# A change to a kernel

A Trainium2 kernel in raw Bass. Each change is traced through the code before it is run; then its result is given, and at the end why.

## The inputs

From the reference program:

~~~python
D_MODEL = 1024
BATCH = 1
SEQ = 256
DEPTH = 1
CHUNK = 64
CONV_WIDTH = 512
CONV_GROUPS = 8
CONV_TAPS = 3
N_HEADS = 8
HEAD_DIM = 64
ATTN_WIDTH = N_HEADS * HEAD_DIM
D_FF = 4 * D_MODEL
Q_BLOCK = 128
N_MOD = 6
EPS = 1e-6
IN_COLS = 3 * CONV_WIDTH + 3 * ATTN_WIDTH + 2 * D_MODEL
CONV_CH = 256
CONV_WIDTH_2 = 31
N_Q_HEADS = 12
N_KV_HEADS = 4
Q_PER_KV = N_Q_HEADS // N_KV_HEADS
NSA_WIDTH = N_Q_HEADS * HEAD_DIM
MIX_WIDTH = CONV_CH + NSA_WIDTH
KV_WIDTH = N_KV_HEADS * HEAD_DIM
CMP_LEN = 32
CMP_STRIDE = 16
CMP_HIDDEN = 256
SEL_BLOCK = 64
SEL_TOPK = 8
WINDOW = 512
Q_BLOCK_2 = 64
N_BRANCH = 3
FORCED_BONUS = 1000.0
D_FF_2 = -(-8 * D_MODEL // (3 * 256)) * 256
IN_COLS_2 = 2 * CONV_CH + NSA_WIDTH + 6 * KV_WIDTH + N_BRANCH * N_Q_HEADS
_drawn_inputs = setup_inputs
def setup_inputs(seed=0):
    out = dict(first_inputs(seed))
    for name, value in second_inputs(seed + 1).items():
        if name != "x":
            out[name + "_2"] = value
    return out
def setup_inputs(seed=0):
    import zlib
    import numpy as np
    out = dict(_drawn_inputs(seed))
    spreads = {}
    factors = {'b_ada': 3.136,
     'conv_b_2': 8.0,
     'conv_ln_g_2': 3.736,
     'conv_ln_b_2': 26.869,
     'cmp_k_pe_2': 48.864,
     'cmp_v_pe_2': 3.433}
    for name, (base, spread) in spreads.items():
        noise = np.random.default_rng([zlib.crc32(name.encode()), seed]).standard_normal(out[name].shape)
        drawn = base * np.exp(spread * noise) if base else spread * noise
        out[name] = jnp.asarray(drawn.astype(out[name].dtype))
    for name, factor in factors.items():
        out[name] = (out[name] * factor).astype(out[name].dtype)
    return out
~~~

## The kernel

This version passes the check below. Parts that the changes do not touch are left out, as marked.

~~~python
import math
import numpy as np
import concourse.bass as bass
from concourse import mybir
ALU = mybir.AluOpType
ACT = mybir.ActivationFunctionType
AX = mybir.AxisListType
F32 = mybir.dt.float32
F32R = mybir.dt.float32r
I32 = mybir.dt.int32
P = 128
CHUNK_COLS = 256
CHUNK_TILES = 8
N_RAW = 4
N_SPLIT = 3
# ... lines 16 to 31 left out
        self.engine = engine
        self.passed = {}
    def wait_ge(self, semaphore, value):
        if self.passed.get(id(semaphore), 0) < value:
            self.passed[id(semaphore)] = value
            self.engine.wait_ge(semaphore, value)
class BankPlan:
    def __init__(self):
        self.bank = {}
# ... lines 41 to 44 left out
    def use(self, key, semaphore, value):
        self.pos += 1
        b = self.ring[self.pos % len(self.ring)]
        self.bank[key] = b
        self.free[key] = self.last.get(b)
        self.last[b] = (semaphore, value)
def build(nc, a, out):
    T, D = a["x"].shape[1], a["x"].shape[2]
    TT, DT = T // P, D // P
# ... lines 54 to 56 left out
    HD = 64
    ATTN = a["w_proj_attn"].shape[1]
    HEADS = ATTN // HD
    FF = a["w_mlp_in"].shape[2]
# ... lines 61 to 76 left out
    FT, FT2 = FF // P, FF2 // P
    SUMS = 3
    from contextlib import ExitStack
    fixed = ExitStack()
    with fixed:
        def sem(name):
            return fixed.enter_context(nc.semaphore(name))
        def alloc(stack, name, shape, dt=F32):
            return stack.enter_context(nc.sbuf_tensor(name, shape, dt))
        bank = [fixed.enter_context(nc.psum_tensor(f"bank{i}", [P, 512], F32)) for i in range(8)]
        raw = [alloc(fixed, f"raw{i}", [P, CHUNK_TILES * CHUNK_COLS]) for i in range(N_RAW)]
        w_hi = [alloc(fixed, f"w_hi{i}", [P, CHUNK_TILES * CHUNK_COLS], F32R) for i in range(N_SPLIT)]
        w_lo = [alloc(fixed, f"w_lo{i}", [P, CHUNK_TILES * CHUNK_COLS], F32R) for i in range(N_SPLIT)]
        singles = alloc(fixed, "singles", [P, 8])
        eps, scratch1, mean_of, rstd_out = (singles[:, 0:1], singles[:, 1:2], singles[:, 2:3], singles[:, 4:4 + TT])
        rms_col = alloc(fixed, "rms_col", [P, 3, TT])
# ... lines 93 to 99 left out
        x_T = alloc(fixed, "x_T", [P, DT, T])
        act_hi = alloc(fixed, "act_hi", [P, DT, T], F32R)
        act_lo = alloc(fixed, "act_lo", [P, DT, T], F32R)
        wide = [alloc(fixed, f"wide{i}", [P, DT, T]) for i in range(3)]
        squares = wide[2]
# ... lines 105 to 183 left out
        with ExitStack() as own:
            ffn_hi = alloc(own, "ffn_hi", [P, DT, T], F32R)
            ffn_lo = alloc(own, "ffn_lo", [P, DT, T], F32R)
            hidden2_hi = alloc(own, "hidden2_hi", [P, FT2, T], F32R)
            hidden2_lo = alloc(own, "hidden2_lo", [P, FT2, T], F32R)
# ... lines 189 to 208 left out
        def cols(name, first, n):
            part, at = row_at[name]
            return col_tile[part][:, at + first:at + first + n]
# ... lines 212 to 266 left out
        product_of = {}
# ... lines 268 to 283 left out
        DOWN = len(product_at)
        for s in columns(w("w_down_2")):
            plan_product(s)
        N_PRODUCTS = len(product_at)
        DOWN_PARTS = (N_PRODUCTS - DOWN) // (DT // 2)
# ... lines 289 to 291 left out
        def tiles_of(p):
            source = plan[product_at[p]][2]
            return source.shape[0] // P, source.shape[1]
        def raw_view(i):
            source = plan[i][2]
            kt, n_cols = source.shape[0] // P, source.shape[1]
# ... lines 298 to 301 left out
        hi_split, lo_split, lo_split_pool = sem("hi_split"), sem("lo_split"), sem("lo_split_pool")
        product_done, compressed = sem("product_done"), sem("compressed")
# ... lines 304 to 307 left out
        sums_done, rms_set, rstd_set = sem("sums_done"), sem("rms_set"), sem("rstd_set")
# ... lines 309 to 322 left out
        col_summed, col_rms, col_rstd, rstd_spread = (
            sem(n) for n in ("col_summed", "col_rms", "col_rstd", "rstd_spread"))
# ... lines 325 to 344 left out
            sem(n) for n in ("s2_turned", "prob_copied", "s2_attended", "heads2_copied"))
        heads2_added, heads2_hi, heads2_lo = sem("heads2_added"), sem("heads2_hi"), sem("heads2_lo")
        out2_added = sem("out2_added")
        gate_scaled, gate_silu, gate_pool, gate_up, hid2_hi, hid2_lo = (
# ... lines 349 to 354 stand in the diff
        POOL_LOW = (OUT2, OUT2 + 1)
        def low_ready(p):
            if p in POOL_LOW:
                return lo_split_pool, POOL_LOW.index(p) + 1
            return lo_split, p + 1 - sum(o < p for o in POOL_LOW)
        squared_by = (5, 9, 13)
        ready_h1 = [((tiles_hi, k + 1), (tiles_lo, k + 1)) for k in range(DT)]
# ... lines 362 to 370 left out
        ready_hid2 = [((hid2_hi, k // 2 + 1), (hid2_lo, k // 2 + 1)) for k in range(FT2)]
# ... lines 372 to 377 left out
        banks = BankPlan()
# ... lines 379 to 398 left out
        banks.ring = [b for b in range(8) if b != SUMS]
# ... lines 400 to 426 left out
        banks.ring = [0, 1]
        for h in range(QH + 3):
            for stage in head_stages.get(h, ()):
                if stage.startswith("out"):
                    banks.use(stage, heads2_added, int(stage[3:]) + 1)
                elif stage in stage_free:
                    banks.use(stage, *stage_free[stage])
                if stage == "values":
                    banks.use("repeated", vc_set, 2)
            if h < len(in2_heads) and not in2_heads[h].startswith("w1"):
                banks.use(in2_heads[h], *in2_free[in2_heads[h]])
        banks.use(f"out{QH // 2 - 1}", heads2_added, QH // 2)
# ... lines 439 to 443 left out
        banks.last[O2_BANK] = (heads2_copied, QH // 2)
        banks.ring = [b for b in range(8) if b != SUMS]
        for i in range(DT // 2):
            banks.use(OUT2 + i, out2_added, i + 1)
        for i in range(FT2 // 2):
            banks.use(("gate", i), gate_scaled, i + 1)
            banks.use(("up", i), gate_up, i + 1)
        OUT_BANKS = {(0, 0): 4, (1, 0): 5, (0, 1): 6, (1, 1): 7}
# ... lines 452 to 457 stand in the diff
        EXT_I, ROWS_SET, TABLES, K_ROWS, Q_BASE = 2, 10, 18, 22, 23
        def sync_program(e):
            sp = Program(e)
            for at, source in rows[0]:
                e.dma_start(row_tile[0][at:at + source.shape[0], :], source).then_inc(rows_landed[0], 16)
            for i, (kind, n, source) in enumerate(plan):
                if i >= N_RAW:
# ... lines 465 to 469 left out
                    else:
                        sp.wait_ge(*low_ready(m))
                e.dma_start(raw_view(i), source.rearrange("(k p) c -> p k c", p=P)).then_inc(raw_landed[i % N_RAW], 16)
            for part in range(2):
                sp.wait_ge(out_set_dve, part + 1)
                e.dma_start(out[0, 0:P, part * 4 * P:(part + 1) * 4 * P],
                            x_nat[:, 0, part * 4 * P:(part + 1) * 4 * P]).then_inc(stored, 16)
            sp.wait_ge(stored, 16 * 2 * TT)
        def tensor_program(e):
            pe = Program(e)
            def start_bank(key):
# ... lines 481 to 487 stand in the diff
                wl = w_lo[slot][:, 0:kt * n_cols].rearrange("p (k c) -> p k c", k=kt)
# ... lines 489 to 494 stand in the diff
                                pe.wait_ge(*ready[k0 + k][0])
                            elif n == 1:
                                pe.wait_ge(*ready[k0 + k][1])
                            else:
                                pe.wait_ge(*low_ready(p))
                        if tokens_first:
# ... lines 501 to 515 stand in the diff
                    passes(p + 1, o1, hi, lo, ready, k, 0, True, True)
            def transpose_rows(group):
                b = start_bank(f"rows{group}")
                first, n = rows[group][0][0], sum(s.shape[0] for _, s in rows[group])
# ... lines 520 to 523 left out
            def modulation_sum(v):
# ... lines 525 to 527 left out
                for k in range(DT):
                    i = e.matmul(o[:, k:k + 1], acc[:, k * P:(k + 1) * P], ones[:, 0:1], start=True, stop=True,
                                 skip_group_check=True)
                i.then_inc(mod_summed, 1)
            def sum_tiles(tiles, first, last, ready):
                pe.wait_ge(*ready)
                for n, k in enumerate(tiles):
                    i = e.matmul(bank[SUMS][:, 0:T], ones[:], squares[:, k, :], start=first and n == 0,
                                 stop=last and n == len(tiles) - 1, skip_group_check=True)
                if last:
                    i.then_inc(sums_done, 1)
            def sum_columns(i, n, ready=None):
                pe.wait_ge(consts, 3)
                if ready is not None:
                    pe.wait_ge(*ready)
                else:
# ... lines 544 to 551 stand in the diff
                for _ in range(n):
                    e.matmul(o[:, 0:P], ident[:], ident[:], start=True, stop=True, skip_group_check=True)
            def spread_rstd(n):
                b = start_bank(("rstd", n))
                pe.wait_ge(col_rstd, n + 1)
                for tt in range(TT):
                    t = e.matmul(b[:, tt * P:(tt + 1) * P], turned_rstd[:, n, tt:tt + 1].to_broadcast([P, P]), ident[:],
                                 start=tt == 0, stop=tt == TT - 1, skip_group_check=True)
# ... lines 560 to 562 left out
            for i in range(DT // 2):
                b = start_bank(("x", i))
                for j in range(2):
                    for tt in range(TT):
                        t = e.transpose(b[:, j * T + tt * P:j * T + (tt + 1) * P],
                                        x_nat[:, tt, (2 * i + j) * P:(2 * i + j + 1) * P], ident[:])
# ... lines 569 to 577 stand in the diff
                if h >= 2:
                    pe.wait_ge(stick_beta, h)
                for first, last, keys in ((0, P, P), (P, T, T)):
                    for half in range(2):
                        own_ = slice(half * HD, (half + 1) * HD)
                        at = 0 if first == 0 else P
                        t = e.matmul(bank[S_BANKS[half]][:, at:at + keys], q_T[own_, h // 2, first:last],
                                     k_T[own_, h // 2, 0:keys], start=True, stop=True, skip_group_check=True)
# ... lines 586 to 594 left out
            def stick_output(h):
# ... lines 596 to 599 left out
                for tt in range(TT):
                    for half in range(2):
                        o = bank[O_BANK][half * HD:(half + 1) * HD, :]
                        v_ = v_nat[:, tt, (h + half) * HD:(h + half + 1) * HD]
                        w_ = weight_T[(h + half) % len(weight_T)]
                        t = e.matmul(o[:, tt * P:T], v_, w_[:, 2 * tt * P:(2 + tt) * P], start=tt == 0, stop=tt == TT - 1,
                                     skip_group_check=True)
                        if tt == TT - 1:
                            t.then_inc(stick_out, 1)
            for p, (name, i) in enumerate(in1_order):
                step = p - 6
                if 0 <= step < HEADS and step % 2 == 0:
                    stick_scores(step)
                if 1 <= step <= HEADS:
# ... lines 614 to 620 stand in the diff
                for p in range(first, first + PROJ):
                    kt, n_cols = tiles_of(p)
                    wh = w_hi[p % N_SPLIT][:].rearrange("p (k c) -> p k c", k=kt)
                    wl = w_lo[p % N_SPLIT][:].rearrange("p (k c) -> p k c", k=kt)
                    for j in range(PROJ_BANKS):
                        o = start_bank((first, (p - first) * PROJ_BANKS + j))
                        for k in range(kt):
                            for m in range(CHUNK_COLS // P):
                                cut = slice(j * CHUNK_COLS + m * P, j * CHUNK_COLS + (m + 1) * P)
                                for n, (wp, ap) in enumerate(((wh, hi), (wh, lo), (wl, hi))):
                                    if n == 0:
                                        pe.wait_ge(hi_split, p + 1)
                                        pe.wait_ge(*ready[k][0])
                                    elif n == 1:
                                        pe.wait_ge(*ready[k][1])
                                    else:
                                        pe.wait_ge(*low_ready(p))
                                    t = e.matmul(o[:, m * T:(m + 1) * T], wp[:, k, cut], ap[:, k, :],
                                                 start=k == 0 and m == 0 and n == 0, stop=k == kt - 1 and n == 2,
                                                 skip_group_check=True)
                        if j < PROJ_BANKS - 1:
                            t.then_inc(proj_part, 1)
                    t.then_inc(product_done, 1)
# ... lines 644 to 654 left out
            o, o1 = start_bank(MLP1), start_bank(MLP1 + 1)
            keep_busy(8, o)
            pe.wait_ge(col_rms, 1)
            for i in range(DT // 2):
                sum_columns(i, 1)
                keep_busy(1, o)
            spread_rstd(1)
            keep_busy(5, o)
            two_products(MLP1, o, o1, act_hi, act_lo, ready_h2)
            for p in range(MLP1 + 2, MLP2):
                product(p, start_bank(p), act_hi, act_lo, ready_h2)
                if p == GATE2_SUM_AFTER:
                    modulation_sum(GATE2)
            PARTS = FT // CHUNK_TILES
            for i in range(DT // 2):
                o = start_bank(("mlp_out", i))
                for r in range(PARTS):
                    product(MLP2 + i * PARTS + r, o, hidden_hi, hidden_lo, ready_hid, k0=r * CHUNK_TILES,
                            start=(r == 0), stop=(r == PARTS - 1))
                if i >= 2:
                    if i == 2:
                        pe.wait_ge(col_rms, 2)
# ... lines 677 to 685 stand in the diff
            for name in in2_first[2:]:
                product(product_of[name], start_bank(name), *act2, tokens_first=(name == "g"))
                if name == in2_first[2]:
                    b = start_bank("rstd")
# ... lines 690 to 693 left out
            def turn(h):
                pe.wait_ge(probs_dve, 2 * h + 2)
                for br, blocks in enumerate(PROB_BLOCKS):
# ... lines 697 to 701 left out
                    for i, at in enumerate(blocks):
                        t = e.transpose(b[:, i * P:(i + 1) * P], score[h % IN_FLIGHT][:, at * P:(at + 1) * P], ident[:])
                    t.then_inc(s2_turned, 1)
            def scores(h):
# ... lines 706 to 711 left out
                for tt, (mask, keys) in enumerate(((mask4[:, 0:2 * P], P), (mask4[:, P:4 * P], T))):
# ... lines 713 to 719 left out
                    e.matmul(b[:, 0:keys], q2[:, h, tt * P:(tt + 1) * P], ks_T[:, g, 0:keys], start=False, stop=False,
                             skip_group_check=True)
                    e.matmul(b[:, keys:2 * keys], q2[:, h, tt * P:(tt + 1) * P], kw_T[:, g, 0:keys], start=False, stop=True,
                             skip_group_check=True).then_inc(s2_scored, 1)
# ... lines 724 to 741 left out
            def compress(name):
                i, half = raw_at[name], int(name[3])
                second = name[2] == "v"
                if half == 0:
                    pe.wait_ge(cmp_paired_dve, KV + 1 if not second else 2 * (KV + 1))
                    pe.wait_ge(cmp_paired_act, KV if not second else 2 * KV)
                    pe.wait_ge(rms_set, 3 if second else 2)
                pe.wait_ge(raw_landed[i % N_RAW], 16 * (i // N_RAW + 1))
                src = raw_view(i)
                for j in range(CHUNK_TILES):
                    flat_in = cmp_in[:, j].rearrange("p g c -> p (g c)")
                    t = e.matmul(bank[SUMS][0:N_WINDOWS, 0:CMP_HID], flat_in[:, half:half + N_WINDOWS], src[:, j, :],
                                 start=(half == 0 and j == 0), stop=(half == 1 and j == CHUNK_TILES - 1),
                                 skip_group_check=True)
# ... lines 756 to 763 left out
            def cmp_keys():
# ... lines 765 to 767 left out
                for m in range(2):
                    t = e.matmul(b[0:HD, 0:KV * N_CMP], w2k[:, m, :], cmp_hid[:, m, :], start=(m == 0), stop=(m == 1),
                                 skip_group_check=True)
                t.then_inc(kc_made, 1)
            def cmp_values():
# ... lines 773 to 781 left out
                e.matmul(b[0:C_ROWS, 0:KVW], repeat, vc_nat, start=True, stop=True,
                         skip_group_check=True).then_inc(vc_repeated, 1)
# ... lines 784 to 821 left out
            def conv_mean():
                pe.wait_ge(cmp_copied, 1)
                pe.wait_ge(tap_dve, CT2 * TAPS2)
                for j in range(CT2):
                    t = e.matmul(bank[SUMS][:, 0:T], ones[:], conv_acc[:, j, :], start=(j == 0), stop=(j == CT2 - 1),
                                 skip_group_check=True)
# ... lines 828 to 831 left out
            for h in range(QH + 3):
# ... lines 833 to 857 left out
                if h < len(in2_heads):
# ... lines 859 to 861 left out
                    else:
                        product(product_of[name], start_bank(name), *act2, tokens_first=name in ("vs", "vw"))
# ... lines 864 to 866 left out
            for i in range(DT // 2):
                product(OUT2 + i, start_bank(OUT2 + i), act_hi, act_lo, ready_mix2)
# ... lines 869 to 873 left out
            for i in range(FT2 // 2):
                b, b_up = start_bank(("gate", i)), None
                if i == 0:
                    b_up = start_bank(("up", i))
                    two_products(GU, b, b_up, ffn_hi, ffn_lo, ready_ffn)
                    ffn_sums(DT // 2 - 2)
                    ffn_sums(DT // 2 - 1)
# ... lines 881 to 913 stand in the diff
            act = Program(e)
            loads = 0
            def preload(func):
# ... lines 917 to 920 left out
                e.activation(scratch1[:], eps[:], func).then_inc(scratch_set, 1)
                loads += 1
            def high(p):
                i, slot = product_at[p], p % N_SPLIT
                kt, n_cols = tiles_of(p)
                act.wait_ge(raw_landed[i % N_RAW], 16 * (i // N_RAW + 1))
                if p >= N_SPLIT:
                    act.wait_ge(product_done, p - N_SPLIT + 1)
                e.activation(w_hi[slot][:, 0:kt * n_cols], raw[i % N_RAW][:, 0:kt * n_cols],
                             ACT.Copy).then_inc(hi_split, 1)
            def high_after(i):
                n = step_of[i] + N_SPLIT
                if n < len(steps) and plan[steps[n]][0] == "w":
                    high(plan[steps[n]][1])
            def root(norm, width, n_sums):
                act.wait_ge(consts, 2)
                act.wait_ge(sums_done, n_sums)
                e.activation(rms[:], bank[SUMS][:, 0:T], ACT.Sqrt, scale=1.0 / width, bias=eps[:, 0:1]).then_inc(rms_set, 1)
# ... lines 939 to 945 stand in the diff
            for group in (1, 2):
                for at, source in rows[group]:
                    e.dma_start(row_tile[group // 2][at:at + source.shape[0], :], source).then_inc(rows_landed[group], 16)
            for i in range(DT // 2):
                src = pair(bank[banks.bank["x", i]])
                act.wait_ge(x_turned, i + 1)
                e.activation(x_T[:, 2 * i:2 * i + 2, :], src, ACT.Copy).then_inc(x_copied, 1)
                e.activation(squares[:, 2 * i:2 * i + 2, :], src, ACT.Square).then_inc(squared, 1)
            root(0, D, 1)
            act.wait_ge(gains_set, 2)
            act.wait_ge(x_copied, DT // 2)
# ... lines 957 to 962 stand in the diff
                e.activation(act_hi[:, k, :], wide[1][:, k, :], ACT.Identity,
                             bias=mod[:, SHIFT1 * DT + k:SHIFT1 * DT + k + 1]).then_inc(tiles_hi, 1)
# ... lines 965 to 971 stand in the diff
                if 0 <= step < HEADS:
                    b = bank[S_BANKS[step % 2]]
                    act.wait_ge(stick_scored, step + 1)
# ... lines 975 to 978 left out
                if 2 <= step < HEADS + 2 and step % 2:
                    n = (step - 2) // 2
                    act.wait_ge(stick_out, 2 * n + 2)
                    e.activation(heads_hi[:, n:n + 1, :], bank[O_BANK][:, 0:T].rearrange("p (k t) -> p k t", k=1),
                                 ACT.Copy).then_inc(heads1_hi, 1)
                high_after(product_at[p])
                src = pair(bank[banks.bank[p]])
                s2 = slice(2 * i, 2 * i + 2)
                if name == "c":
                    act.wait_ge(product_done, p + 1)
                    e.activation(c_gate[:, s2, :], src, ACT.Copy).then_inc(c_copied, 1)
                elif name == "b":
                    act.wait_ge(product_done, p + 1)
                    e.activation(b_gate[:, s2, :], src, ACT.Copy).then_inc(b_copied, 1)
                elif name in ("ga", "gb"):
                    act.wait_ge(product_done, p + 1)
# ... lines 995 to 1004 left out
            for i in range(DT // 2):
# ... lines 1006 to 1011 left out
                e.activation(act_hi[:, 2 * i:2 * i + 2, :], wide[1][:, 2 * i:2 * i + 2, :], ACT.Copy).then_inc(merged_hi, 1)
            def branch_tiles(i, done, key, branch, gain, branch_set):
                src = pair(bank[banks.bank[key]])
                act.wait_ge(product_done, done)
                e.activation(squares[:, 2 * i:2 * i + 2, :], src, ACT.Square).then_inc(squared, 1)
# ... lines 1017 to 1019 left out
            act.wait_ge(product_done, OUT1 + 2)
# ... lines 1021 to 1030 left out
            for i in range(DT // 2):
                act.wait_ge(*residual_at(0, "plus", i))
                e.activation(squares[:, 2 * i:2 * i + 2, :], x_T[:, 2 * i:2 * i + 2, :], ACT.Square).then_inc(squared, 1)
            column_root(1)
            for k in range(DT):
                act.wait_ge(h2_scaled, k + 1)
                act.wait_ge(mod_set, 5)
                e.activation(act_hi[:, k, :], wide[1][:, k, :], ACT.Identity,
                             bias=mod[:, SHIFT2 * DT + k:SHIFT2 * DT + k + 1]).then_inc(tiles_hi, 1)
# ... lines 1040 to 1078 left out
            def cmp_hidden(which):
                src = bank[banks.bank[f"hidden{which}"]][:, 0:2 * P].rearrange("p (m g c) -> p m g c", m=2, c=N_CHUNKS)
                act.wait_ge(cmp_pe_set, which + 1)
                for m in range(2):
                    e.activation(cmp_hid[:, m, :].rearrange("p (g n) -> p g n", g=KV), src[:, m, 0:KV, 0:N_CMP], ACT.Silu,
                                 bias=cmp_pe[:, m:m + 1]).then_inc(cmp_hid_set, 1)
# ... lines 1085 to 1141 left out
            def head(h):
# ... lines 1143 to 1150 left out
                if h < QH:
                    par = h % IN_FLIGHT
                    for tt, keys in enumerate((P, T)):
# ... lines 1154 to 1156 left out
                        for br in range(2):
                            c = 2 * tt + br
                            at = 2 * tt * P + br * keys
                            e.activation(score[par][:, at:at + keys], bank[S2_BANKS[tt]][:, br * keys:(br + 1) * keys], ACT.Exp,
                                         bias=neg_max[par][:, c:c + 1], accum_out=total[par][:, c:c + 1]).then_inc(s2_exp, 1)
# ... lines 1162 to 1166 left out
            def head_parts(i):
                act.wait_ge(heads2_added, i + 1)
                e.activation(act_hi[:, CT2 + i, :], heads_o2[i], ACT.Copy).then_inc(heads2_hi, 1)
            for h in range(QH + 3):
                head(h)
                for stage in head_stages.get(h, ()):
                    if stage.startswith("hidden"):
                        cmp_hidden(int(stage[6]))
                    elif stage == "mean":
                        for j in range(CT2):
                            act.wait_ge(centred, j + 1)
                            act.wait_ge(cmp_paired_dve, KV + 1)
                            e.activation(squares[:, j, :], conv_acc[:, j, :], ACT.Square).then_inc(squared, 1)
                    elif stage == "conv_norm":
                        conv_root()
                    elif stage == "c_scores":
# ... lines 1183 to 1187 left out
                        act.wait_ge(product_done, OUT2)
                        e.activation(act_hi[:, 0:CT2, :], conv_acc, ACT.Copy).then_inc(conv_hi, 1)
# ... lines 1190 to 1208 left out
            for i in range(DT // 2):
# ... lines 1210 to 1212 left out
                act.wait_ge(product_done, OUT2)
                act.wait_ge(heads2_lo, QH // 2)
                for k in (2 * i, 2 * i + 1):
                    e.activation(ffn_hi[:, k, :], x_T[:, k, :], ACT.Copy, scale=cols("ffn_norm_2", k, 1)).then_inc(tiles_hi, 1)
                e.activation(squares[:, 2 * i:2 * i + 2, :], x_T[:, 2 * i:2 * i + 2, :], ACT.Square).then_inc(squared, 1)
            high_after(product_at[OUT2 + DT // 2 - 1])
            act.wait_ge(sums_done, 4)
            e.activation(rms[:], bank[SUMS][:, 0:T], ACT.Sqrt, scale=1.0 / D, bias=eps[:, 0:1]).then_inc(rms_set, 1)
            preload(ACT.Silu)
            for i in range(FT2 // 2):
# ... lines 1223 to 1232 left out
                    high_after(product_at[p + 1])
                act.wait_ge(gate_up, i + 1)
                e.activation(hidden2_hi[:, 2 * i:2 * i + 2, :], s_, ACT.Copy).then_inc(hid2_hi, 1)
            preload(ACT.Sqrt)
# ... lines 1237 to 1244 stand in the diff
                    e.activation(normed[:, k, :], x_T[:, k, :], ACT.Copy, scale=cols("final_norm", k, 1)).then_inc(close_scaled, 1)
            act.wait_ge(closed_sums, 1)
            e.activation(rstd_out[:], bank[SUMS][:, 0:TT], ACT.Sqrt, scale=1.0 / D, bias=eps[:, 0:1]).then_inc(rms_out_set, 1)
            act.wait_ge(rstd_out_set, 1)
            act.wait_ge(hid2_lo, FT2 // 2)
            for part in range(2):
                dst = x_nat[:, 1, part * 4 * P:(part + 1) * 4 * P]
                act.wait_ge(closed_turns, 4 * part + 4)
                e.activation(dst, bank[OUT_BANKS[1, part]][:], ACT.Copy, scale=rstd_out[:, 1:2]).then_inc(out_set_act, 1)
                act.wait_ge(out_set_act, part + 1)
                e.dma_start(out[0, P:2 * P, part * 4 * P:(part + 1) * 4 * P], dst).then_inc(stored, 16)
        def vector_program(e):
# ... lines 1257 to 1273 left out
            def low(p):
                i, slot = product_at[p], p % N_SPLIT
                kt, n_cols = tiles_of(p)
                dve.wait_ge(hi_split, p + 1)
                e.tensor_tensor(w_lo[slot][:, 0:kt * n_cols], raw[i % N_RAW][:, 0:kt * n_cols],
                                w_hi[slot][:, 0:kt * n_cols].bitcast(F32), ALU.subtract).then_inc(lo_split, 1)
# ... lines 1280 to 1297 left out
            def modulation(v):
                b = bank[banks.bank["mod", v]]
                dve.wait_ge(mod_summed, mod_no[v] + 1)
                e.tensor_tensor(mod[:, v * DT:(v + 1) * DT], b[:, 0:DT], cols("b_ada", v * DT, DT),
                                ALU.add).then_inc(mod_set, 1)
            def reciprocal(norm, out_=None):
                dve.wait_ge(rms_set, norm + 1)
                e.reciprocal(rstd[:] if out_ is None else out_, rms[:]).then_inc(rstd_set, 1)
            def pair(b):
                return b[:].rearrange("p (k t) -> p k t", k=2)
            e.memset(ones[:], 1.0).then_inc(consts, 1)
            e.memset(eps[:], EPS).then_inc(consts, 1)
            e.memset(mean_of[:], 1.0 / D).then_inc(consts, 1)
# ... lines 1311 to 1317 left out
            e.tensor_scalar(scale1[:], mod[:, SCALE1 * DT:(SCALE1 + 1) * DT], 1.0, None, ALU.add).then_inc(gains_set, 1)
# ... lines 1319 to 1756 left out
            for i in range(DT // 2):
                s2 = slice(2 * i, 2 * i + 2)
                dve.wait_ge(product_done, OUT2 + i + 1)
                e.tensor_tensor(x_T[:, s2, :], x_T[:, s2, :], pair(bank[banks.bank[OUT2 + i]]), ALU.add).then_inc(out2_added, 1)
# ... lines 1761 to 1769 left out
            for i in range(FT2 // 2):
# ... lines 1771 to 1775 left out
                dve.wait_ge(product_done, p + 2 if i == 0 else p + 1)
                dve.wait_ge(rstd_set, 4)
                if i >= 4:
                    dve.wait_ge(hid2_hi, i - 3)
                    dve.wait_ge(hid2_lo, i - 3)
                e.tensor_tensor(s_, pair(bank[banks.bank["gate", i]]), rstd_2, ALU.mult).then_inc(gate_scaled, 1)
                if i:
                    low_after(product_at[p])
                dve.wait_ge(product_done, p + 2)
                dve.wait_ge(gate_pool, i + 1)
                e.tensor_tensor(s_, pair(bank[banks.bank["up", i]]), s_, ALU.mult).then_inc(gate_up, 1)
                dve.wait_ge(hid2_hi, i + 1)
                dve.wait_ge(gate_up, i + 1)
                e.tensor_tensor(hidden2_lo[:, 2 * i:2 * i + 2, :], s_, hidden2_hi[:, 2 * i:2 * i + 2, :].bitcast(F32),
                                ALU.subtract).then_inc(hid2_lo, 1)
                if i:
                    low_after(product_at[p + 1])
# ... lines 1793 to 1798 stand in the diff
            dve.wait_ge(rms_out_set, 1)
            e.reciprocal(rstd_out[:], rstd_out[:]).then_inc(rstd_out_set, 1)
            dve.wait_ge(rstd_out_set, 1)
            for part in range(2):
                dve.wait_ge(closed_turns, 4 * part + 3)
                e.tensor_scalar(x_nat[:, 0, part * 4 * P:(part + 1) * 4 * P], bank[OUT_BANKS[0, part]][:], rstd_out[:, 0:1],
                                None, ALU.mult).then_inc(out_set_dve, 1)
        c_gated = sem("c_gated")
        def gpsimd_program(e):
# ... lines 1808 to 1837 left out
            for i in range(DT // 2 - 1):
# ... lines 1839 to 1841 left out
                e.tensor_tensor(g2, g2, wide[2][:, 2 * i:2 * i + 2, :], ALU.add).then_inc(merged_pool, 1)
            pool.wait_ge(product_done, IN2)
# ... lines 1844 to 1882 left out
            for p in POOL_LOW:
                i, slot = product_at[p], p % N_SPLIT
                kt, n_cols = tiles_of(p)
# ... lines 1886 to 1928 left out
~~~

## The check

Each version is built for the chip and then run in the instruction-level simulator with its race detector on. The run must end, and the outputs must be finite and agree with the reference within bounds. A version can fail by a data race, a semaphore race, a deadlock, NaN or inf, wrong values, a read of memory that it has not written, or a refusal by the build. The simulator fills memory that was never written with NaN and refuses most reads of bytes that still belong to an earlier tile.

## Change 1, to the kernel above

~~~diff
--- before.py
+++ after.py
@@ -349,6 +349,7 @@
             sem(n) for n in ("gate_scaled", "gate_silu", "gate_pool", "gate_up", "hid2_hi", "hid2_lo"))
         down_added, close_squared, close_scaled, closed_sums, closed_turns = (
             sem(n) for n in ("down_added", "close_squared", "close_scaled", "closed_sums", "closed_turns"))
+        down_half, last_scaled = sem("down_half"), sem("last_scaled")
         rms_out_set, rstd_out_set, out_set_act, out_set_dve = (
             sem(n) for n in ("rms_out_set", "rstd_out_set", "out_set_act", "out_set_dve"))
         scratch_set = sem("scratch_set")
@@ -452,6 +453,7 @@
         banks.ring = [0, 1, 2]
         for i in range(DT // 2):
             banks.use(("down", i), down_added, i + 1)
+        banks.use(("down", DT // 2), down_added, DT // 2 + 1)
         out_bank_free = {b: banks.last[b] for b in OUT_BANKS.values()}
         S_BANKS, T_BANK, O_BANK = (4, 5), 6, 7
         mod_no = {v: n for n, v in enumerate((SCALE1, SHIFT1, GATE1, SHIFT2, SCALE2, GATE2))}
@@ -481,7 +483,7 @@
                 if banks.free[key] is not None:
                     pe.wait_ge(*banks.free[key])
                 return bank[banks.bank[key]]
-            def passes(p, o, hi, lo, ready, k, k0, start, stop, tokens_first=False):
+            def passes(p, o, hi, lo, ready, k, k0, start, stop, tokens_first=False, parts=(0, 1, 2), second=None):
                 slot = p % N_SPLIT
                 kt, n_cols = tiles_of(p)
                 wh = w_hi[slot][:, 0:kt * n_cols].rearrange("p (k c) -> p k c", k=kt)
@@ -489,6 +491,8 @@
                 n_m = TT if tokens_first else n_cols // P
                 for m in range(n_m):
                     for n, (wp, ap) in enumerate(((wh, hi), (wh, lo), (wl, hi))):
+                        if n not in parts:
+                            continue
                         if m == 0:
                             if n == 0:
                                 pe.wait_ge(hi_split, p + 1)
@@ -501,15 +505,19 @@
                             dst = o[:, m * n_cols:(m + 1) * n_cols]
                             lhs, rhs = ap[:, k0 + k, m * P:(m + 1) * P], wp[:, k, :]
                         else:
-                            dst = o[:, m * T:(m + 1) * T]
+                            dst = o[:, m * T:(m + 1) * T] if second is None else (o, second)[m][:, 0:T]
                             lhs, rhs = wp[:, k, m * P:(m + 1) * P], ap[:, k0 + k, :]
-                        i = e.matmul(dst, lhs, rhs, start=start and k == 0 and m == 0 and n == 0,
+                        i = e.matmul(dst, lhs, rhs, start=start and k == 0 and (m == 0 or second is not None) and n == 0,
                                      stop=stop and k == kt - 1 and n == 2, skip_group_check=True)
-                if k == kt - 1:
+                if k == kt - 1 and 2 in parts:
                     i.then_inc(product_done, 1)
-            def product(p, o, hi, lo, ready, k0=0, start=True, stop=True, tokens_first=False):
+            def product(p, o, hi, lo, ready, k0=0, start=True, stop=True, tokens_first=False, second=None):
                 for k in range(tiles_of(p)[0]):
-                    passes(p, o, hi, lo, ready, k, k0, start, stop, tokens_first)
+                    passes(p, o, hi, lo, ready, k, k0, start, stop, tokens_first, second=second)
+            def product_low_last(p, o, hi, lo, ready):
+                for parts in ((0, 1), (2,)):
+                    for k in range(DT):
+                        passes(p, o, hi, lo, ready, k, 0, True, True, parts=parts)
             def two_products(p, o, o1, hi, lo, ready):
                 for k in range(DT):
                     passes(p, o, hi, lo, ready, k, 0, True, True)
@@ -544,8 +552,9 @@
                     pe.wait_ge(squared, squared_by[n] + i)
                 for tt in range(TT):
                     for k in (2 * i, 2 * i + 1):
-                        t = e.matmul(bank[SUMS][:, tt:tt + 1], squares[:, k, tt * P:(tt + 1) * P], mean_of[:],
-                                     start=k == 0 and tt == 0, stop=k == DT - 1, skip_group_check=True)
+                        t = e.matmul(bank[SUMS][:, tt * HD:(tt + 1) * HD], squares[:, k, tt * P:(tt + 1) * P],
+                                     mean_of.to_broadcast([P, HD]), start=k == 0 and tt == 0, stop=k == DT - 1,
+                                     skip_group_check=True)
                 if i == DT // 2 - 1:
                     t.then_inc(col_summed, 1)
             def keep_busy(n, o):
@@ -569,9 +578,11 @@
                 t.then_inc(x_turned, 1)
             for i in range(DT // 2):
                 sum_tiles((2 * i, 2 * i + 1), i == 0, i == DT // 2 - 1, (squared, i + 1))
+            keep_busy(8, bank[O_BANK])
             modulation_sum(SCALE1)
             transpose_rows(1)
             transpose_rows(2)
+            keep_busy(24, bank[O_BANK])
             modulation_sum(SHIFT1)
             def stick_scores(h):
                 pe.wait_ge(qk_copied, 4)
@@ -614,7 +625,10 @@
                     stick_transpose(step - 1)
                 if 2 <= step < HEADS + 2 and step % 2:
                     stick_output(step - 3)
-                product(p, start_bank(p), act_hi, act_lo, ready_h1, tokens_first=(name == "v"))
+                if p in (1, 2):
+                    product_low_last(p, start_bank(p), act_hi, act_lo, ready_h1)
+                else:
+                    product(p, start_bank(p), act_hi, act_lo, ready_h1, tokens_first=(name == "v"))
                 if p == 2 * ADA_CHUNKS - 1:
                     modulation_sum(GATE1)
             def projection(first, hi, lo, ready):
@@ -677,9 +691,12 @@
                     sum_columns(i - 2, 2)
             sum_columns(2, 2)
             sum_columns(3, 2)
+            o, o1 = start_bank("cu"), start_bank("cv")
+            keep_busy(2, o)
             spread_rstd(2)
+            keep_busy(11, o)
             act2 = act_hi, act_lo, ready_hn
-            two_products(product_of["cu"], start_bank("cu"), start_bank("cv"), *act2)
+            two_products(product_of["cu"], o, o1, *act2)
             pe.wait_ge(col_rms, 3)
             for i in range(DT // 2):
                 sum_tiles((2 * i, 2 * i + 1), i == 0, i == DT // 2 - 1, (squared, 16 + i + 1))
@@ -881,33 +898,59 @@
                 else:
                     product(GU + 2 * i, b, ffn_hi, ffn_lo, ready_ffn)
                     product(GU + 2 * i + 1, start_bank(("up", i)), ffn_hi, ffn_lo, ready_ffn)
-            def close(i):
-                pe.wait_ge(close_squared, i + 1)
+            def close(i, tiles, squares_ready, scaled_ready):
+                pe.wait_ge(*squares_ready)
                 if i == 0:
                     pe.wait_ge(rms_set, 4)
                 for tt in range(TT):
-                    for k in (2 * i, 2 * i + 1):
+                    for k in tiles:
                         t = e.matmul(bank[SUMS][:, tt:tt + 1], squares[:, k, tt * P:(tt + 1) * P], ones[:, 0:1],
                                      start=(k == 0 and tt == 0), stop=(k == DT - 1), skip_group_check=True)
-                if i == DT // 2 - 1:
+                if tiles[-1] == DT - 1:
                     t.then_inc(closed_sums, 1)
-                pe.wait_ge(close_scaled, 2 * i + 2)
+                pe.wait_ge(*scaled_ready)
                 for tt in range(TT):
                     b = OUT_BANKS[tt, i // 2]
                     if i % 2 == 0:
                         pe.wait_ge(*out_bank_free[b])
-                    for k in (2 * i, 2 * i + 1):
+                    for k in tiles:
                         t = e.transpose(bank[b][:, k % 4 * P:(k % 4 + 1) * P], normed[:, k, tt * P:(tt + 1) * P], ident[:])
-                    t.then_inc(closed_turns, 1)
+                    if tiles[-1] % 2:
+                        t.then_inc(closed_turns, 1)
+            def close_pair(i):
+                close(i, (2 * i, 2 * i + 1), (close_squared, i + 1), (close_scaled, 2 * i + 2))
+            def product_by_halves(p, os_, hi, lo, ready, k0):
+                slot = p % N_SPLIT
+                kt, n_cols = tiles_of(p)
+                wh = w_hi[slot][:, 0:kt * n_cols].rearrange("p (k c) -> p k c", k=kt)
+                wl = w_lo[slot][:, 0:kt * n_cols].rearrange("p (k c) -> p k c", k=kt)
+                pe.wait_ge(hi_split, p + 1)
+                pe.wait_ge(*low_ready(p))
+                for m in range(2):
+                    for k in range(kt):
+                        for part in range(2):
+                            pe.wait_ge(*ready[k0 + k][part])
+                        for n, (wp, ap) in enumerate(((wh, hi), (wh, lo), (wl, hi))):
+                            i = e.matmul(os_[m][:, 0:T], wp[:, k, m * P:(m + 1) * P], ap[:, k0 + k, :], start=False,
+                                         stop=k == kt - 1 and n == 2, skip_group_check=True)
+                    i.then_inc(down_half if m == 0 else product_done, 1)
+            LAST = DT // 2 - 1
             for i in range(DT // 2):
-                o = start_bank(("down", i))
+                o, second = start_bank(("down", i)), None
+                if i == LAST:
+                    second = start_bank(("down", i + 1))
                 for r in range(DOWN_PARTS):
-                    product(DOWN + i * DOWN_PARTS + r, o, hidden2_hi, hidden2_lo, ready_hid2, k0=r * CHUNK_TILES,
-                            start=(r == 0), stop=(r == DOWN_PARTS - 1))
+                    p = DOWN + i * DOWN_PARTS + r
+                    if p == N_PRODUCTS - 1:
+                        product_by_halves(p, (o, second), hidden2_hi, hidden2_lo, ready_hid2, r * CHUNK_TILES)
+                    else:
+                        product(p, o, hidden2_hi, hidden2_lo, ready_hid2, k0=r * CHUNK_TILES,
+                                start=(r == 0), stop=(r == DOWN_PARTS - 1), second=second)
                 if i >= 2:
-                    close(i - 2)
-            close(DT // 2 - 2)
-            close(DT // 2 - 1)
+                    close_pair(i - 2)
+            close_pair(LAST - 1)
+            for j in range(2):
+                close(LAST, (DT - 2 + j,), (close_squared, LAST + 1 + j), (last_scaled, j + 1))
         normed = wide[1]
         relu = [wide[0][:, 2 * i:2 * i + 2, :] for i in range(4)]
         def scalar_program(e):
@@ -939,7 +982,7 @@
             def column_root(n):
                 act.wait_ge(consts, 2)
                 act.wait_ge(col_summed, n + 1)
-                e.activation(rms_col[:, n, :], bank[SUMS][:, 0:TT], ACT.Sqrt, bias=eps[:, 0:1]).then_inc(col_rms, 1)
+                e.activation(rms_col[:, n, :], bank[SUMS][:, 0:TT * HD:HD], ACT.Sqrt, bias=eps[:, 0:1]).then_inc(col_rms, 1)
             def pair(b):
                 return b[:].rearrange("p (k t) -> p k t", k=2)
             e.dma_start(x_nat, a["x"][0].rearrange("(t p) d -> p t d", p=P)).then_inc(x_landed, 16)
@@ -957,6 +1000,7 @@
             for k in range(DT):
                 e.activation(wide[1][:, k, :], x_T[:, k, :], ACT.Copy, scale=scale1[:, k:k + 1]).then_inc(y_scaled, 1)
             high(0)
+            high(1)
             act.wait_ge(mod_set, 2)
             for k in range(DT):
                 act.wait_ge(y_normed, k + 1)
@@ -965,7 +1009,6 @@
             preload(ACT.Sigmoid)
             for dst, name in ((w2k, "cmp_k_w2_2"), (w2v, "cmp_v_w2_2")):
                 e.dma_start(dst[:], w(name).rearrange("(m p) d -> p m d", p=P)).then_inc(w2_landed, 16)
-            high(1)
             high(2)
             for p, (name, i) in enumerate(in1_order):
                 step = p - 6
@@ -1237,8 +1280,13 @@
             for i in range(DT // 2):
                 for r in range(DOWN_PARTS):
                     high_after(product_at[DOWN + i * DOWN_PARTS + r])
+                act.wait_ge(sums_done, 4)
+                if i == DT // 2 - 1:
+                    for k in (2 * i, 2 * i + 1):
+                        act.wait_ge(down_added, k - i + 1)
+                        e.activation(squares[:, k, :], x_T[:, k, :], ACT.Square).then_inc(close_squared, 1)
+                    break
                 act.wait_ge(down_added, i + 1)
-                act.wait_ge(sums_done, 4)
                 x_tiles = x_T[:, 2 * i:2 * i + 2, :]
                 e.activation(squares[:, 2 * i:2 * i + 2, :], x_tiles, ACT.Square).then_inc(close_squared, 1)
                 for k in (2 * i, 2 * i + 1):
@@ -1793,6 +1841,18 @@
             for i in range(DT // 2):
                 for r in range(DOWN_PARTS):
                     low_after(product_at[DOWN + i * DOWN_PARTS + r])
+                if i == DT // 2 - 1:
+                    for j, k in enumerate((2 * i, 2 * i + 1)):
+                        if j == 0:
+                            dve.wait_ge(down_half, 1)
+                        else:
+                            dve.wait_ge(product_done, N_PRODUCTS)
+                        e.tensor_tensor(x_T[:, k, :], x_T[:, k, :], bank[banks.bank["down", i + j]][:, 0:T], ALU.add).then_inc(down_added, 1)
+                        dve.wait_ge(down_added, i + 1 + j)
+                        dve.wait_ge(hid2_lo, FT2 // 2)
+                        e.tensor_scalar(normed[:, k, :], x_T[:, k, :], cols("final_norm", k, 1), None,
+                                        ALU.mult).then_inc(last_scaled, 1)
+                    break
                 dve.wait_ge(product_done, DOWN + (i + 1) * DOWN_PARTS)
                 s2 = slice(2 * i, 2 * i + 2)
                 e.tensor_tensor(x_T[:, s2, :], x_T[:, s2, :], pair(bank[banks.bank["down", i]]), ALU.add).then_inc(down_added, 1)
~~~

### Trace

1. The diff, in order.
 - Adds semaphores `down_half` and `last_scaled`.
 - Adds a bank use `("down", 4)` on ring [0, 1, 2].
 - `passes` gains `parts` and `second`; `product` forwards `second`; `product_low_last` is new.
 - `sum_columns` writes 64 columns per `tt` in `bank[SUMS]`.
 - Two `keep_busy` calls write bank 7 early.
 - Products 1 and 2 use `product_low_last`.
 - "cu" and "cv" take their banks before `spread_rstd(2)`, with `keep_busy` into "cu".
 - `close` takes tiles and waits; `product_by_halves` is new; the down loop splits its last pair over two banks.
 - `column_root` reads columns 0 and 64.
 - `high(1)` moves up.
 - The ScalarE and VectorE tails handle tiles 6 and 7 singly.

2. Column sums. TT = 2 and HD = 64, so `tt` 0 writes columns 0:64 and `tt` 1 writes 64:128. First trip (i = 0): `tt` 0, k 0 carries start; k 1 accumulates; `tt` 1, k 0 has no start. Does it add to stale data? The Trainium skill's PSUM page says a starting matmul clears the written bits of the whole 2 KiB bank in its quadrants, so columns 64:128 are overwritten first, then added to by the later `k`. Each column gets sum/D, because `mean_of` is a [P, 1] column broadcast to [P, 64]. `0:TT * HD:HD` is 0:128:64, two elements, matching `rms_col[:, n, :]`. ScalarE may read fp32 PSUM with that step. `turned_rstd` already uses `to_broadcast` on a column. Values agree.

3. Early `keep_busy(8, bank[O_BANK])` and `keep_busy(24, ...)`. They write bank 7, columns 0:128, with no wait. Can another engine still read bank 7? The first call follows `sum_tiles` with `squared` up to 4; each Square follows its Copy on ScalarE, so x banks are evacuated. Row groups and modulation sums take ring banks whose early uses are in lines 379 to 398, left out. If such a piece lands in bank 7, a VectorE read could meet the write. The printed lines show no such piece. The next writers of bank 7 are `stick_output` matmuls, also TensorE, which issue in order and begin with start. This is unresolved, with no printed conflict. `ident` was needed already by the x transposes, so it is written.

4. `product_low_last`, p = 1. First sweep: k = 0..7 with n 0 and 1; start only at k = 0, m = 0, n = 0. m = 1 finds clear bits and overwrites. Second sweep: n = 2 adds, stop at k = 7. `product_done` increments only when `2 in parts` and k = 7, once. At m = 0 the low wait is still reached, since n = 2 enters the wait branch. Is p = 1 or 2 a "v" product, which needs `tokens_first`? `in1_order` is left out. `stick_scores(0)` comes before product 6 and waits `qk_copied` 4, so four of the six earlier products are q and k; "v" is first needed by `stick_output(0)` at p = 9. Nothing printed puts "v" at 1 or 2.

5. `high(1)` before `mod_set` 2. It waits only `raw_landed`, as 1 < N_SPLIT. Can that landing need ScalarE work that now comes later? The chunk's slot is released by the chunk four earlier. Products 0 and 1 are the first two weights, so the chunk four back can be an adaptive one, whose consumer is not shown on ScalarE. Order 0, 1, 2 of `hi_split` is kept. No cycle appears in the printed lines.

6. "cu" and "cv" banks early. `start_bank` waits on the previous users of those banks before `keep_busy` writes. Could that release need `spread_rstd(2)`? On the seven-bank ring the nearest pieces, `mlp_out` 0 to 3, ("rstd", 2), "cu" and "cv", fit in seven distinct banks if planned consecutively, so the previous users are MLP products, drained long before. MLP1 already takes its banks before `spread_rstd(1)`. The real product then starts with start=True over the filler.

7. Down banks. Five uses on three banks: down 3 shares with down 0 (free at `down_added` 1), down 4 with down 1 (free at 2). Both values arrive from whole-pair adds before the split. FT2 = 2816/128 = 22, so parts have 8, 8 and 6 tiles. For i = 3, r = 0: m = 0 starts in `o`, m = 1 starts in `second`, by `(m == 0 or second is not None)`. r = 1 adds. r = 2 is `N_PRODUCTS - 1`: all of m = 0 for k = 16..21, then `down_half` 1; all of m = 1, then `product_done` reaches N_PRODUCTS. `hi_split`, `low_ready` and both ready parts are waited for.

8. VectorE tail. j = 0: waits `down_half` 1 and adds the down 3 bank, columns 0:256, to tile 6; `down_added` becomes 4. TensorE is then in another bank; the PSUM page forbids only the same bank and quadrant, so there is no collision. TensorE matmuls complete in order, so `down_half` covers all of m = 0. The wait on `down_added` 4 precedes the read of `x_T[:, 6, :]`, which covers the same-engine hazard the VectorE page warns of. j = 1: `product_done`, then `down_added` 5, tile 7. `normed` is `wide[1]`; waits on `hid2_lo`, and earlier ones on `gate_pool` and `hid2_hi`, close its earlier uses.

9. ScalarE tail. k = 6 waits 6 − 3 + 1 = 4; k = 7 waits 5. `sums_done` 4 still precedes every write to `squares`. `close_squared` goes 1, 2, 3, then 4, 5. `close_scaled` stops at 6, and `close_pair(2)` waits 6. The last two closes wait `close_squared` 4 and 5, `last_scaled` 1 and 2. All are reachable.

10. `close` counts. `closed_sums` fires only with tile 7. `closed_turns`: two per pair, i = 0..2 gives 6; tile 6 gives none; tile 7 gives 7 after bank 6 and 8 after bank 7. VectorE waits 3 and 7, ScalarE 4 and 8, as before. Tile 6 transposes into both banks earlier in issue order, so a read at 7 finds bank 6 complete while TensorE is in bank 7. Bank-free waits happen at i = 2, ahead of i = 3.

11. Weighing. The tail counts balance, and the sums are unchanged in value. The riskiest new access in the printed code is the half-bank read of down 3 beside ongoing matmuls, closed by `down_half` on the last m = 0 matmul and by the separate `second` bank. The remaining doubt is bank 7 in the early filler, whose ring is left out. The forecast is a pass.

Verdict before the run: it passes the check (chance of passing: 80 in 100).

### Result

The version passed the check. It also gave the right result on a Trainium2 chip.

## Why change 1 passed

A near version failed with a data race:

~~~text
PsumBankConflict: PSUM bank conflict (core 0): DVE READ(bank2) and the earlier PE WRITE(bank2) both use PSUM bank 2, partitions 0-31, and nothing orders them: the earlier instruction is PE instruction #5768 and engine DVE is only synchronized with PE instructions through #5750.
Prior Instruction I-6742 :  PE Matmult out=[dt.float32@bank2_set+256:[[512, 128], [1, 256]]] in=[dt.float32r@hidden2_hi_set+5376:[[5632, 128], [1, 256]], dt.float32r@w_lo1_set+1408:[[2048, 128], [1, 128]]] start_tensor_calc=False stop_tensor_calc=True tile_size=(128, 128) tile_position=(0, 0)  update:S[product_done]++1
[cut]
~~~

From that version to this one:

~~~diff
--- before.py
+++ after.py
@@ -454,4 +454,5 @@
         for i in range(DT // 2):
             banks.use(("down", i), down_added, i + 1)
+        banks.use(("down", DT // 2), down_added, DT // 2 + 1)
         out_bank_free = {b: banks.last[b] for b in OUT_BANKS.values()}
         S_BANKS, T_BANK, O_BANK = (4, 5), 6, 7
@@ -483,5 +484,5 @@
                     pe.wait_ge(*banks.free[key])
                 return bank[banks.bank[key]]
-            def passes(p, o, hi, lo, ready, k, k0, start, stop, tokens_first=False, parts=(0, 1, 2)):
+            def passes(p, o, hi, lo, ready, k, k0, start, stop, tokens_first=False, parts=(0, 1, 2), second=None):
                 slot = p % N_SPLIT
                 kt, n_cols = tiles_of(p)
@@ -505,13 +506,13 @@
                             lhs, rhs = ap[:, k0 + k, m * P:(m + 1) * P], wp[:, k, :]
                         else:
-                            dst = o[:, m * T:(m + 1) * T]
+                            dst = o[:, m * T:(m + 1) * T] if second is None else (o, second)[m][:, 0:T]
                             lhs, rhs = wp[:, k, m * P:(m + 1) * P], ap[:, k0 + k, :]
-                        i = e.matmul(dst, lhs, rhs, start=start and k == 0 and m == 0 and n == 0,
+                        i = e.matmul(dst, lhs, rhs, start=start and k == 0 and (m == 0 or second is not None) and n == 0,
                                      stop=stop and k == kt - 1 and n == 2, skip_group_check=True)
                 if k == kt - 1 and 2 in parts:
                     i.then_inc(product_done, 1)
-            def product(p, o, hi, lo, ready, k0=0, start=True, stop=True, tokens_first=False):
+            def product(p, o, hi, lo, ready, k0=0, start=True, stop=True, tokens_first=False, second=None):
                 for k in range(tiles_of(p)[0]):
-                    passes(p, o, hi, lo, ready, k, k0, start, stop, tokens_first)
+                    passes(p, o, hi, lo, ready, k, k0, start, stop, tokens_first, second=second)
             def product_low_last(p, o, hi, lo, ready):
                 for parts in ((0, 1), (2,)):
@@ -919,5 +920,5 @@
             def close_pair(i):
                 close(i, (2 * i, 2 * i + 1), (close_squared, i + 1), (close_scaled, 2 * i + 2))
-            def product_by_halves(p, o, hi, lo, ready, k0):
+            def product_by_halves(p, os_, hi, lo, ready, k0):
                 slot = p % N_SPLIT
                 kt, n_cols = tiles_of(p)
@@ -931,17 +932,19 @@
                             pe.wait_ge(*ready[k0 + k][part])
                         for n, (wp, ap) in enumerate(((wh, hi), (wh, lo), (wl, hi))):
-                            i = e.matmul(o[:, m * T:(m + 1) * T], wp[:, k, m * P:(m + 1) * P], ap[:, k0 + k, :], start=False,
+                            i = e.matmul(os_[m][:, 0:T], wp[:, k, m * P:(m + 1) * P], ap[:, k0 + k, :], start=False,
                                          stop=k == kt - 1 and n == 2, skip_group_check=True)
                     i.then_inc(down_half if m == 0 else product_done, 1)
             LAST = DT // 2 - 1
             for i in range(DT // 2):
-                o = start_bank(("down", i))
+                o, second = start_bank(("down", i)), None
+                if i == LAST:
+                    second = start_bank(("down", i + 1))
                 for r in range(DOWN_PARTS):
                     p = DOWN + i * DOWN_PARTS + r
                     if p == N_PRODUCTS - 1:
-                        product_by_halves(p, o, hidden2_hi, hidden2_lo, ready_hid2, r * CHUNK_TILES)
+                        product_by_halves(p, (o, second), hidden2_hi, hidden2_lo, ready_hid2, r * CHUNK_TILES)
                     else:
                         product(p, o, hidden2_hi, hidden2_lo, ready_hid2, k0=r * CHUNK_TILES,
-                                start=(r == 0), stop=(r == DOWN_PARTS - 1))
+                                start=(r == 0), stop=(r == DOWN_PARTS - 1), second=second)
                 if i >= 2:
                     close_pair(i - 2)
@@ -1840,5 +1843,4 @@
                     low_after(product_at[DOWN + i * DOWN_PARTS + r])
                 if i == DT // 2 - 1:
-                    b = pair(bank[banks.bank["down", i]])
                     for j, k in enumerate((2 * i, 2 * i + 1)):
                         if j == 0:
@@ -1846,5 +1848,5 @@
                         else:
                             dve.wait_ge(product_done, N_PRODUCTS)
-                        e.tensor_tensor(x_T[:, k, :], x_T[:, k, :], b[:, j, :], ALU.add).then_inc(down_added, 1)
+                        e.tensor_tensor(x_T[:, k, :], x_T[:, k, :], bank[banks.bank["down", i + j]][:, 0:T], ALU.add).then_inc(down_added, 1)
                         dve.wait_ge(down_added, i + 1 + j)
                         dve.wait_ge(hid2_lo, FT2 // 2)
~~~

The place most easily broken is the last down pair, where VectorE now reads the first half while TensorE still multiplies the second. What keeps it right is a bank per half: `second = start_bank(("down", i + 1))`, the destination `(o, second)[m][:, 0:T]` in the ordinary parts, and `os_[m][:, 0:T]` in `product_by_halves`. VectorE adds tile 6 after `dve.wait_ge(down_half, 1)` from `bank[banks.bank["down", i + j]][:, 0:T]`, a bank whose last matmul raised `down_half`; the second half's matmuls write the other bank.

The near version put both halves in one bank: `o[:, m * T:(m + 1) * T]`, read as `b[:, j, :]`. Its message names a DVE read and a PE write, both in bank 2, with nothing ordering them. The PE write is at `bank2_set+256` and raises `product_done`: it is the closing matmul of the second half. DVE was synchronized only through PE #5750, against #5768; the gap of 18 is 6 tiles times 3 passes, the whole second half. The reader is likely the tile 6 add after `down_half`. Columns 0:256 and 256:512 are disjoint, but the rule, in the message and on the PSUM page, goes by bank and 32-partition quadrant.

Starting each half with its own flag also matters: `(m == 0 or second is not None)` clears the second bank's bits.

The trace in hindsight. Steps 7 and 8 decided it: step 7 followed both halves into separate banks and step 8 tested the early read against the bank rule.

Step 6 is not false at "fit in seven distinct banks if planned consecutively": the uses it lists are four `mlp_out`, ("rstd", 2), "cu" and "cv", which is seven for seven banks, and `start_bank("rstd")` comes after them. The planning order is left out, so its conclusion about previous users was conditional.

Steps 3, 4, 5 and 6 rested on left-out lines: the early bank ring, `in1_order`, the chunk plan and the planning order. The pass settles for the simulator's check that the early `keep_busy` writes to bank 7 meet no reader, that products 1 and 2 tolerate the missing `tokens_first`, and that moving `high(1)` makes no deadlock. The chip run gave the right result.

To carry over. When a product is split so that VectorE reads one half while TensorE still accumulates the other, check that the halves lie in different PSUM banks, since disjoint columns of one bank and quadrant still conflict, and that each bank gets its own starting matmul.
